# A change to a kernel

A Trainium2 kernel in Tile. Each change is traced through the code before it is run; then its result is given, and at the end why.

## The inputs

From the reference program:

~~~python
D_MODEL = 1024
BATCH = 1
SEQ = 1024
DEPTH = 1
CTX_LEN = 256
GRID_W = 64
EPS = 1e-6
SSD_EXPAND = 2
D_INNER = SSD_EXPAND * D_MODEL
HEAD_DIM = 64
N_HEADS = D_INNER // HEAD_DIM
N_GROUPS = 8
HEADS_PER_GROUP = N_HEADS // N_GROUPS
D_STATE = 128
D_CONV = 5
CHUNK = 128
DT_MIN = 1e-3
DT_MAX = 1e-1
GS = N_GROUPS * D_STATE
CONV_DIM = D_INNER + 2 * GS
FFT_WIDTH = D_MODEL
FFT_GROUPS = 8
FFT_GROUP_DIM = FFT_WIDTH // FFT_GROUPS
N_BRANCH = 2
DT_START = CONV_DIM
Z_START = DT_START + 2 * N_HEADS
FFT_START = Z_START + D_INNER
GATE_START = FFT_START + FFT_WIDTH
IN_WIDTH = GATE_START + N_BRANCH * D_MODEL
SSD_IN_WIDTH = Z_START
D_FF = 256 * ((8 * D_MODEL + 3 * 256 - 1) // (3 * 256))
kernel_name = 'hybrid_ssd_fourier_dit_block'
_first_inputs = setup_inputs
_narrow_inputs = setup_inputs
~~~

The reference program's inputs, by name, type and shape:

~~~text
x: float32 [1, 1024, 1024]
c: float32 [1, 1024]
ctx: float32 [1, 256, 1024]
c_ctx: float32 [1024]
w_ada: float32 [1, 1024, 6144]
b_ada: float32 [1, 6144]
norm1_g: float32 [1, 1024]
w_in: float32 [1, 1024, 9280]
conv_w: float32 [1, 5, 4096]
conv_b: float32 [1, 4096]
dt_bias: float32 [1, 2, 32]
a_log: float32 [1, 2, 32]
d_skip: float32 [1, 32]
ssd_norm_g: float32 [1, 2048]
w_ssd_out: float32 [1, 2048, 1024]
w_fft_out: float32 [1, 1024, 1024]
w_o: float32 [1, 1024, 1024]
norm2_g: float32 [1, 1024]
w_ffn_in: float32 [1, 1024, 5632]
w_ffn_out: float32 [1, 2816, 1024]
final_g: float32 [1024]
~~~

## The kernel

This version passes the check below. Parts that the changes do not touch are left out, as marked.

~~~python
import math
from contextlib import ExitStack
import numpy as np
import concourse.bass as bass
import concourse.tile as tile
from concourse import mybir
F32 = mybir.dt.float32
F32R = mybir.dt.float32r
AF = mybir.ActivationFunctionType
ALU = mybir.AluOpType
PSUM = bass.MemoryType.PSUM
P = 128
D = 1024
KT = D // P
L = 1024
LC = 256
NT = L // P
NTA = (L + LC) // P
NG = 8
HPG = 4
HD = 64
NFF = 22
EPS = 1e-6
V_C, V_CC, V_N1, V_N2, V_BA, V_CW, V_CB, V_SG = 0, 8, 16, 24, 32, 80, 240, 272
NV = 288
def half_cols():
    cols = []
    for i in range(8):
        if i == 0:
            cols.append([0, 1, 2, 3, 32, 63, 62, 61])
        else:
            cols.append([4 * i + q for q in range(4)] + [64 - 4 * i - q for q in range(4)])
    return cols
def tables():
# ... lines 35 to 50 left out
    def stage_c(blk, sign):
# ... lines 52 to 56 left out
        for j, (r, c) in enumerate(outs):
            ci, cn = blk.index(c), blk.index((-c) % 64)
            for q in range(16):
                if sign > 0:
                    t[q * 8 + ci, j] += cas16[neg[r], q]
                    t[q * 8 + cn, j] += cas16[r, q]
                else:
                    t[q * 8 + cn, j] += cas16[neg[r], q]
                    t[q * 8 + ci, j] -= cas16[r, q]
# ... lines 66 to 120 left out
def build(nc, tc, h, o, hook=None, stop=None):
    es = ExitStack()
    with es:
        _build(nc, tc, h, o, hook, stop, es)
def _build(nc, tc, h, o, hook, stop, es):
    def scratch(name, shape):
        t = tc.dram_tile(list(shape), F32, name=name)
        if hook is not None:
            hook(name, t)
        return t
    def pool(name, side="left", bufs=1, space=None):
        kw = {} if space is None else dict(space=space)
        return tc.tile_pool(name=name, bufs=bufs, side=side, reuse_waits="tile", **kw)
    s_x = [scratch(f"s_x{g}", [P, 2, NTA, P]) for g in range(NG)]
# ... lines 135 to 145 left out
    misc = const.tile([P, 6, P], F32, name="misc")
    nc.sync.dma_start(out=misc, in_=h["t_misc"].rearrange("p (a b) -> p a b", b=P))
    ident, tri_f, tri_b, e127, e0, ones = [misc[:, i, :] for i in range(6)]
    vecs = const.tile([P, NV], F32, name="vecs")
    nc.sync.dma_start(out=vecs, in_=h["vecs"])
    nhalf = const.tile([P, 16], F32, name="nhalf")
    nc.vector.memset(nhalf, -0.5)
    onec = const.tile([P, 1], F32, name="onec")
    nc.vector.memset(onec, 1.0 / D)
    ada = const.tile([P, 16, 2], F32, name="ada")
    sc1 = const.tile([P, 2, KT], F32, name="sc1")
    sv = const.tile([P, 2, KT], F32, name="sv")
    svt = const.tile([P, 2 * KT], F32, name="svt")
    ada2 = const.tile([P, 16], F32, name="ada2")
    sc2 = const.tile([P, 8], F32, name="sc2")
    wstack = ExitStack()
    wp = wstack.enter_context(pool("wp", "left"))
    NRAW, NHL = 2, 3
    def wload(src, cols=1024):
        raw = wp.tile([P, 1024], F32, name="wraw", bufs=NRAW)
        nc.sync.dma_start(out=raw[:, :cols], in_=src)
        return wsplit(raw, cols)
    def wsplit(raw, cols=1024):
        hi = wp.tile([P, 1024], F32R, name="whi", bufs=NHL)
        lo = wp.tile([P, 1024], F32R, name="wlo", bufs=NHL)
        nc.scalar.copy(out=hi[:, :cols], in_=raw[:, :cols])
        nc.gpsimd.tensor_tensor(out=lo[:, :cols], in0=raw[:, :cols], in1=hi[:, :cols].bitcast(F32), op=ALU.subtract)
        return hi, lo
    def mm3(ps, a, b, start, stop):
        nc.tensor.matmul(ps, lhsT=a[0], rhs=b[0], start=start, stop=False)
        nc.tensor.matmul(ps, lhsT=a[0], rhs=b[1], start=False, stop=False)
        nc.tensor.matmul(ps, lhsT=a[1], rhs=b[0], start=False, stop=stop)
    def mm3m(dsts, a, start, stop):
        for i, j in ((0, 0), (0, 1), (1, 0)):
            for ps, b in dsts:
                nc.tensor.matmul(ps, lhsT=a[i], rhs=b[j], start=start and (i, j) == (0, 0),
                                 stop=stop and (i, j) == (1, 0))
    right = ExitStack()
    hpool = right.enter_context(pool("hpool", "right"))
    h_hi = [hpool.tile([P, L], F32R, name=f"hhi{k}") for k in range(KT)]
    h_lo = [hpool.tile([P, L], F32R, name=f"hlo{k}") for k in range(KT)]
    dpool = right.enter_context(pool("dpool", "right"))
    dt_all = dpool.tile([P, NTA, 64], F32, name="dt_all")
    a_all = dpool.tile([P, NTA, 64], F32, name="a_all")
    wst_all = dpool.tile([P, NTA, 64], F32, name="wst_all")
    ea_all = dpool.tile([P, NT, 64], F32, name="ea_all")
    decp = dpool.tile([P, 9, 2, 32], F32, name="decp")
    rows = dpool.tile([P, 160], F32, name="rows")
# ... lines 194 to 196 left out
    hc_hi = [hcpool.tile([P, LC], F32R, name=f"hchi{k}") for k in range(KT)]
    hc_lo = [hcpool.tile([P, LC], F32R, name=f"hclo{k}") for k in range(KT)]
    ppm = phA.enter_context(pool("ppm", "left", space=PSUM))
    def in_ps():
        return ppm.tile([P, 512], F32, name="mm", bufs=3)
    def in_k(pss, w, k, ctx):
        sl = slice(k * P, k * P + P)
        dst = [(pss[0], (h_hi[k][:, 0:512], h_lo[k][:, 0:512])), (pss[1], (h_hi[k][:, 512:], h_lo[k][:, 512:]))]
        if ctx:
            dst.append((pss[2][:, :LC], (hc_hi[k], hc_lo[k])))
        mm3m(dst, (w[0][:, sl], w[1][:, sl]), k == 0, k == KT - 1)
    with pool("p0", "right") as p0, pool("pp0", "left", space=PSUM) as pp0:
        nc.vector.tensor_scalar(out=svt, in0=vecs[:, 0:16], scalar1=0.5, scalar2=None, op0=ALU.mult)
        th = p0.tile([P, 16], F32, name="th")
        nc.scalar.activation(out=th, in_=svt, func=AF.Tanh)
        nc.vector.scalar_tensor_tensor(out=sv.rearrange("p a b -> p (a b)"), in0=th, scalar=1.0, in1=svt,
                                       op0=ALU.add, op1=ALU.mult)
        xt = [p0.tile([P, L], F32, name=f"xt{k}") for k in range(KT)]
        ct = p0.tile([P, KT, LC], F32, name="ct")
        wa = {}
        def ada_load(hf, k):
            w = wa[(hf, k)] = p0.tile([P, 2, 512], F32, name="wa", bufs=5)
            nc.sync.dma_start(out=w, in_=h["wada1"][hf, k].rearrange("p (a b) -> p a b", a=2))
        def ada_k(hf, k):
            if (hf, k) not in wa:
                ada_load(hf, k)
            w = wa.pop((hf, k))
            for s in range(2):
                nc.tensor.matmul(gv[hf][s][:2, :], lhsT=sv[:, :, k], rhs=w[:, s, :], start=(k == 0), stop=(k == KT - 1))
        ada_load(0, 0)
        nc.sync.dma_start(out=ct, in_=h["cT"])
        ada_load(0, 1)
        for k in range(KT):
            nc.sync.dma_start(out=xt[k], in_=h["xT"][k])
            if k % 2 and k < 6:
                ada_load(0, 2 + k // 2)
        def sumsq(src, n, name):
            acc = p0.tile([P, n], F32, name=name)
            for k in range(KT):
                sq = acc if k == 0 else p0.tile([P, L], F32, name="sq", bufs=2)[:, :n]
                nc.scalar.activation(out=sq, in_=src(k), func=AF.Square)
                if k:
                    nc.vector.tensor_tensor(out=acc, in0=acc, in1=sq, op=ALU.add)
            return acc
        def rstd(sqacc, nt):
            cps = pp0.tile([P, 512], F32, name="cps", tag="cps", bufs=1)
            for t in range(nt):
                nc.tensor.matmul(cps[:, t:t + 1], lhsT=sqacc[:, t * P:(t + 1) * P], rhs=onec, start=True, stop=True)
            ms = p0.tile([P, 16], F32, name="ms", bufs=2)
            nc.vector.tensor_scalar(out=ms[:, :nt], in0=cps[:, :nt], scalar1=EPS, scalar2=None, op0=ALU.add)
            rs = p0.tile([P, 16], F32, name="rs", bufs=2)
            nc.gpsimd.tensor_tensor(out=rs[:, :nt], in0=ms[:, :nt], in1=nhalf[:, :nt], op=ALU.pow)
            return rs
        def rstd_bcast(rs, t0, nt):
            dg = p0.tile([P, L], F32, name="sq", bufs=2)[:, :512].rearrange("p (a b) -> p a b", b=P)
            for t in range(nt):
                nc.vector.tensor_scalar(out=dg[:, t, :], in0=ident, scalar1=rs[:, t0 + t:t0 + t + 1], scalar2=None, op0=ALU.mult)
            bc = in_ps()
            nc.tensor.matmul(bc[:, :nt * P], lhsT=ones, rhs=dg[:, :nt, :], start=True, stop=True)
            return bc
        def ada_end(hf):
            gr = p0.tile([2, 2, 512], F32, name="gr", bufs=1)
            tp = pp0.tile([P, 512], F32, name="gtr", tag="cps", bufs=1)
            for s in (1, 0):
                nc.scalar.copy(out=gr[:, s, :], in_=gv[hf][1 - s][:2, :])
            for s in (1, 0):
                for q in range(4):
                    nc.tensor.transpose(tp[:, (4 * s + q) * 2:(4 * s + q) * 2 + 2], gr[:, s, q * P:q * P + P], ident[:2, :2])
            for s in (1, 0):
                c0 = 8 * s + 4 * hf
                nc.vector.tensor_tensor(out=ada[:, c0:c0 + 4, :], in0=tp[:, 8 * s:8 * s + 8].rearrange("p (a b) -> p a b", b=2),
                                        in1=vecs[:, V_BA + c0:V_BA + c0 + 4, None].to_broadcast([P, 4, 2]), op=ALU.add)
            ks = slice(4 * hf, 4 * hf + 4)
            nc.vector.scalar_tensor_tensor(out=sc1[:, :, ks], in0=ada[:, 8 + 4 * hf:12 + 4 * hf, :].rearrange("p k b -> p b k"), scalar=1.0,
                                           in1=vecs[:, None, V_N1 + 4 * hf:V_N1 + 4 * hf + 4].to_broadcast([P, 2, 4]),
                                           op0=ALU.add, op1=ALU.mult)
        def normed(k):
            for hf in range(2):
                sl = slice(512 * hf, 512 * hf + 512)
                nc.vector.tensor_tensor(out=xt[k][:, sl], in0=xt[k][:, sl], in1=bcs[hf], op=ALU.mult)
        def modulated(k):
            nc.vector.tensor_scalar(out=xt[k], in0=xt[k], scalar1=sc1[:, 0, k:k + 1], scalar2=ada[:, k, 0:1],
                                    op0=ALU.mult, op1=ALU.add)
            nc.scalar.copy(out=h_hi[k], in_=xt[k])
            nc.vector.tensor_tensor(out=h_lo[k], in0=xt[k], in1=h_hi[k].bitcast(F32), op=ALU.subtract)
            cm = ct[:, k, :]
            nc.vector.tensor_scalar(out=cm, in0=cm, scalar1=sc1[:, 1, k:k + 1], scalar2=ada[:, k, 1:2],
                                    op0=ALU.mult, op1=ALU.add)
            nc.scalar.copy(out=hc_hi[k], in_=cm)
            nc.gpsimd.tensor_tensor(out=hc_lo[k], in0=cm, in1=hc_hi[k].bitcast(F32), op=ALU.subtract)
        gv = [[pp0.tile([P, 512], F32, name="gv", bufs=4) for _ in range(2)] for _ in range(2)]
        with tc.manual_schedule(engines={mybir.EngineType.PE}):
            ada_k(0, 0)
            csq = sumsq(lambda k: ct[:, k, :], LC, "csq")
            rsc = rstd(csq, 2)
            ada_k(0, 1)
            ada_k(0, 2)
            bcc = rstd_bcast(rsc, 0, 2)
            sqacc = sumsq(lambda k: xt[k], L, "sqacc")
            for k in range(KT):
                nc.vector.tensor_tensor(out=ct[:, k, :], in0=ct[:, k, :], in1=bcc[:, :LC], op=ALU.mult)
            for k in range(3, 6):
                ada_k(0, k)
            rs = rstd(sqacc, NT)
            for k in range(6, 8):
                ada_k(0, k)
            bcs = [rstd_bcast(rs, t0, 4) for t0 in (0, 4)]
            for k in range(4):
                normed(k)
            ada_k(1, 0)
            ada_end(0)
            ada_k(1, 1)
            for k in range(4):
                modulated(k)
            for k in range(2, 5):
                ada_k(1, k)
            for k in range(4, KT):
                normed(k)
            w0 = wload(h["wxbc"][0])
            for k in range(5, 8):
                ada_k(1, k)
            pss0 = [in_ps() for _ in range(3)]
            in_k(pss0, w0, 0, True)
            ada_end(1)
            for k in range(4, KT):
                modulated(k)
            for k in range(1, KT):
                in_k(pss0, w0, k, True)
    if hook is not None:
        hook("h_hi", h_hi)
        hook("h_lo", h_lo)
        hook("hc_hi", hc_hi)
        hook("hc_lo", hc_lo)
    if stop == "0":
        phA.close(); right.close()
        wstack.close()
        return
    pa = phA.enter_context(pool("pa", "right"))
    ppa = phA.enter_context(pool("ppa", "left", space=PSUM))
    NPAD = 2
    pads = [pa.tile([P, 1286], F32, name=f"pad{i}") for i in range(NPAD)]
    for pd in pads:
        nc.vector.memset(pd[:, 0:2], 0.0)
        nc.vector.memset(pd[:, 1026:1028], 0.0)
        nc.vector.memset(pd[:, 1284:1286], 0.0)
    cwh = pa.tile([P, 192], F32, name="cwh")
    nc.vector.tensor_scalar(out=cwh, in0=vecs[:, V_CW:V_CW + 192], scalar1=0.5, scalar2=None, op0=ALU.mult)
    cst = {}
    csl = {}
    for nm in ("tr", "mm"):
        ppa.tile([P, 512], F32, name=nm, bufs=2 if nm == "tr" else 3)
    nmm = [0]
    def a_ps(n):
        nmm[0] += 1
        return [ppa.tile([P, 512], F32, name="mm", bufs=3) if nmm[0] % 2 else in_ps() for _ in range(n)]
    def a_transposes(b, part):
        kind = "x" if b < 16 else "b"
        if part == 0:
            cst[b] = pa.tile([P, NTA, P], F32, name="cst", bufs=2)
        q0, nq = ((0, 4), (4, 4), (8, 2))[part]
        tp = ppa.tile([P, 4, P], F32, name="tr", bufs=2)
        for q in range(nq):
            c0 = (q0 + q) * P if q0 < 8 else 1026 + q * P
            nc.tensor.transpose(tp[:, q, :], csl[b][:, c0:c0 + P], ident)
        nc.scalar.copy(out=cst[b][:, q0:q0 + nq, :], in_=tp[:, :nq, :])
        if part == 2:
            nc.sync.dma_start(out=s_x[b // 2][:, b % 2] if kind == "x" else s_bt[b - 16], in_=cst.pop(b))
    def phase_a_block(b):
        kind = "x" if b < 16 else ("b" if b < 24 else "c")
        n = 1024 if kind == "c" else 1282
        if b == 0:
            pss = pss0
        else:
            w = wload(h["wxbc"][b])
            pss = a_ps(2 if kind == "c" else 3)
            for k in range(KT):
                in_k(pss, w, k, kind != "c")
                if k in (1, 3, 5) and 0 <= b - 2 < 24:
                    a_transposes(b - 2, k // 2)
        pd = pads[b % NPAD]
        nc.scalar.copy(out=pd[:, 2:514], in_=pss[0])
        nc.scalar.copy(out=pd[:, 514:1026], in_=pss[1])
        if kind != "c":
            nc.scalar.copy(out=pd[:, 1028:1284], in_=pss[2][:, :LC])
        v = pa.tile([P, 1282], F32, name="cv", bufs=2)
        nc.vector.tensor_scalar(out=v[:, :n], in0=pd[:, 0:n], scalar1=cwh[:, 5 * b:5 * b + 1],
# ... lines 383 to 386 left out
        s_ = pa.tile([P, 1282], F32, name="csl", bufs=3)
        csl[b] = s_
        nc.scalar.activation(out=s_[:, :n], in_=v[:, :n], func=AF.Tanh)
        nc.vector.scalar_tensor_tensor(out=s_[:, :n], in0=s_[:, :n], scalar=1.0, in1=v[:, :n], op0=ALU.add, op1=ALU.mult)
        if kind == "c":
# ... lines 392 to 395 left out
    def ada_step(i):
        piece, k = i // KT, i % KT
        if k == 0:
            ada_acc[0] = pa.tile([P, 1024], F32, name="aacc", bufs=1)
        acc = ada_acc[0]
        w = pa.tile([P, 1024], F32, name="wa2", bufs=2)
        nc.sync.dma_start(out=w, in_=h["wada2"][piece, k])
        if k == 0:
            nc.vector.tensor_scalar(out=acc, in0=w, scalar1=sv[:, 0, 0:1], scalar2=None, op0=ALU.mult)
        else:
            nc.vector.scalar_tensor_tensor(out=acc, in0=w, scalar=sv[:, 0, k:k + 1], in1=acc, op0=ALU.mult, op1=ALU.add)
        if k == KT - 1:
            if piece in (0, 3):
                for q in range(2):
                    row = pa.tile([1, 512], F32, name="grow", bufs=1)
                    cps = ppa.tile([P, 512], F32, name="tr", bufs=2)
                    nc.tensor.matmul(cps[:1, :], lhsT=ones[:, 0:1], rhs=acc[:, 512 * q:512 * q + 512], start=True, stop=True)
                    nc.scalar.copy(out=row, in_=cps[:1, :])
                    nc.sync.dma_start(out=s_g[piece // 3][:, 512 * q:512 * q + 512], in_=row)
            else:
                cps = ppa.tile([P, 512], F32, name="tr", bufs=2)
# ... lines 417 to 420 left out
    def phase_dt():
        raw = pa.tile([P, 512], F32, name="wdraw")
        nc.sync.dma_start(out=raw, in_=h["wdt"])
        whi = pa.tile([P, KT, 64], F32R, name="wdhi")
        wlo = pa.tile([P, KT, 64], F32R, name="wdlo")
        rawv = raw.rearrange("p (a b) -> p a b", b=64)
        nc.scalar.copy(out=whi, in_=rawv)
        nc.gpsimd.tensor_tensor(out=wlo, in0=rawv, in1=whi.bitcast(F32), op=ALU.subtract)
        pss = a_ps(3)
        for k in range(KT):
            mm3m([(pss[0][:64], (h_hi[k][:, 0:512], h_lo[k][:, 0:512])),
                  (pss[1][:64], (h_hi[k][:, 512:], h_lo[k][:, 512:])),
                  (pss[2][:64, :LC], (hc_hi[k], hc_lo[k]))], (whi[:, k, :], wlo[:, k, :]), k == 0, k == KT - 1)
        dT = pa.tile([64, 1282], F32, name="dT", tag="cv", bufs=2)
        nc.scalar.copy(out=dT[:, 0:512], in_=pss[0][:64])
        nc.scalar.copy(out=dT[:, 512:1024], in_=pss[1][:64])
        nc.scalar.copy(out=dT[:, 1024:1280], in_=pss[2][:64, :LC])
        u = pa.tile([P, NTA, 64], F32, name="du")
        for q0 in (0, 5):
            tp = ppa.tile([P, 512], F32, name="tr", bufs=2)
# ... lines 441 to 445 left out
        N = NTA * 64
        T = [pa.tile([P, N], F32, name=f"dt{i}") for i in range(4)]
        e, r, pq, acc = T
        nc.vector.scalar_tensor_tensor(out=e, in0=uf, scalar=-1.0, in1=uf, op0=ALU.mult, op1=ALU.min)
        nc.scalar.activation(out=e, in_=e, func=AF.Exp)
        nc.vector.tensor_scalar(out=r, in0=e, scalar1=2.0, scalar2=None, op0=ALU.add)
        nc.vector.reciprocal(out=r, in_=r)
# ... lines 453 to 461 left out
        ae = pa.tile([P, 64], F32, name="ae")
        nc.scalar.activation(out=ae, in_=rows[:, 64:128], func=AF.Exp)
        da = e.rearrange("p (a b) -> p a b", b=64)
        nc.vector.scalar_tensor_tensor(out=da, in0=dt_all, scalar=-1.0, in1=ae[:, None, :].to_broadcast([P, NTA, 64]),
                                       op0=ALU.mult, op1=ALU.mult)
        for d, tri in ((0, tri_f), (1, tri_b)):
            ps = ppa.tile([P, 512], F32, name="tr", bufs=2)
            nc.tensor.matmul(ps[:, :320], lhsT=tri, rhs=da[:, :, 32 * d:32 * d + 32], start=True, stop=True)
            nc.scalar.copy(out=a_all[:, :, 32 * d:32 * d + 32], in_=ps[:, :320].rearrange("p (a b) -> p a b", b=32))
        ex = acc.rearrange("p (a b) -> p a b", b=64)
        for d, sel in ((0, e127), (1, e0)):
            ps = ppa.tile([P, 512], F32, name="tr", bufs=2)
            nc.tensor.matmul(ps[:, :320], lhsT=sel, rhs=a_all[:, :, 32 * d:32 * d + 32], start=True, stop=True)
            psv = ps[:, :320].rearrange("p (a b) -> p a b", b=32)
            nc.vector.tensor_tensor(out=ex[:, :, 32 * d:32 * d + 32], in0=psv, in1=a_all[:, :, 32 * d:32 * d + 32], op=ALU.subtract)
            order = [8, 9, 0, 1, 2, 3, 4, 5, 6] if d == 0 else [9, 8, 7, 6, 5, 4, 3, 2, 1]
            for i, c_ in enumerate(order):
                nc.scalar.activation(out=decp[:, i, d, :], in_=psv[:, c_, :], func=AF.Exp)
        nc.scalar.activation(out=ex, in_=ex, func=AF.Exp)
        nc.vector.tensor_tensor(out=wst_all, in0=dt_all, in1=ex, op=ALU.mult)
        nc.scalar.activation(out=ea_all, in_=a_all[:, :NT, :], func=AF.Exp)
        ar = pa.tile([64, NT, P], F32, name="ar", tag="cst", bufs=2)
        for q0 in (0, 4):
            tp = ppa.tile([P, 4, P], F32, name="tr", bufs=2)
            for q in range(4):
                nc.tensor.transpose(tp[:64, q, :], a_all[:, q0 + q, :], ident)
            nc.scalar.copy(out=ar[:, q0:q0 + 4, :], in_=tp[:64])
        for d in range(2):
            for g in range(NG):
# ... lines 491 to 508 left out
    for nm, shape, bufs in (("bh", [P, 2, P], 4), ("xwf", [P, 256], 2), ("xwb", [P, 256], 2), ("ust", [P, 256], 2), ("gt", [P, 512], 2)):
        pb.tile(shape, F32, name=nm, bufs=bufs)
    def fill_ps():
        return ppb.tile([P, 512], F32, name="fill", bufs=3)
    zs_of = {}
    def tm_units(wi):
        w = [wload(h["wzf"][wi, kh]) for kh in range(2)]
        for t in range(NT):
            ps = fill_ps()[:, :256]
            for k in range(KT):
                hi, lo = w[k // 4]
                wsl = slice((k % 4) * 256, (k % 4) * 256 + 256)
                tsl = slice(t * P, t * P + P)
                mm3(ps, (h_hi[k][:, tsl], h_lo[k][:, tsl]), (hi[:, wsl], lo[:, wsl]), k == 0, k == KT - 1)
            if wi < NG:
                z = pb.tile([P, 256], F32, name="zs", bufs=11)
                nc.scalar.activation(out=z, in_=ps, func=AF.Tanh, scale=0.5)
                nc.vector.scalar_tensor_tensor(out=z, in0=z, scalar=1.0, in1=ps, op0=ALU.add, op1=ALU.mult)
                zs_of[(wi, t)] = z
            else:
                u = pb.tile([P, 256], F32, name="ust", bufs=2)
                nc.scalar.copy(out=u, in_=ps)
                nc.sync.dma_start(out=s_u[wi - NG][:, t, :], in_=u)
            yield
    def gate_units(j):
        hi, lo = wload(h["wgate"][j])
        pss = [fill_ps() for _ in range(2)]
        for k in range(KT):
            sl = slice(k * P, k * P + P)
            mm3m([(pss[0], (h_hi[k][:, 0:512], h_lo[k][:, 0:512])), (pss[1], (h_hi[k][:, 512:], h_lo[k][:, 512:]))],
                 (hi[:, sl], lo[:, sl]), k == 0, k == KT - 1)
            if k == KT - 1:
                for hf in range(2):
                    gt = pb.tile([P, 512], F32, name="gt", bufs=2)
                    nc.scalar.activation(out=gt, in_=pss[hf], func=AF.Tanh, scale=0.5)
                    nc.sync.dma_start(out=s_gate[j][:, 512 * hf:512 * hf + 512], in_=gt)
            if k % 2 == 1:
# ... lines 546 to 552 left out
    class Group:
        def __init__(self, g):
            self.g = g
            self.hs = slice(4 * g, 4 * g + 4)
            self.xh, self.bh = [None] * 5, [None] * 5
            self.bT, self.cT = [None] * 4, [None] * 4
            self.Sf, self.Sb = [], []
            self.yz = [None] * NT
            self.st = {}
        def load_states(self):
            for q in (4, 0, 3, 1, 2):
                t = pb.tile([P, 2, 2, P], F32, name="xh", bufs=8)
                nc.sync.dma_start(out=t, in_=s_x[self.g][:, :, 2 * q:2 * q + 2, :])
                self.xh[q] = t
                t = pb.tile([P, 2, P], F32, name="bh", bufs=4)
                nc.sync.dma_start(out=t, in_=s_bt[self.g][:, 2 * q:2 * q + 2, :])
                self.bh[q] = t
        def load_bc(self, q):
            self.bT[q] = pb.tile([P, 256], F32, name="bT", bufs=2)
            nc.sync.dma_start(out=self.bT[q], in_=s_bT[self.g][:, 256 * q:256 * q + 256])
            self.cT[q] = pb.tile([P, 256], F32, name="cT", bufs=2)
            nc.sync.dma_start(out=self.cT[q], in_=s_cT[self.g][:, 256 * q:256 * q + 256])
        def X(self, c):
            return self.xh[c // 2][:, :, c % 2, :].rearrange("p a (j e) -> p a j e", e=HD)
        def Xj(self, c, j):
            return self.xh[c // 2][:, j // 2, c % 2, (j % 2) * HD:(j % 2) * HD + HD]
        def Bt(self, c):
            return self.bh[c // 2][:, c % 2, :]
        def state_a(self, i):
            g, cf, cb = self.g, orf[i], orb[i]
            xf = pb.tile([P, 256], F32, name="xwf", bufs=2)
            xb = pb.tile([P, 256], F32, name="xwb", bufs=2)
            nc.vector.tensor_tensor(out=v4(xf), in0=self.X(cf), in1=bc4(wst_all[:, cf, self.hs]), op=ALU.mult)
            nc.gpsimd.tensor_tensor(out=v4(xb), in0=self.X(cb), in1=bc4(wst_all[:, cb, 32 + 4 * g:36 + 4 * g]), op=ALU.mult)
            self.st[i] = (xf, xb)
        def state_b(self, i):
            cf, cb = orf[i], orb[i]
            xf, xb = self.st.pop(i)
            st = ppb.tile([P, 512], F32, name="st", bufs=1)
            nc.tensor.matmul(st[:, 0:256], lhsT=self.Bt(cf), rhs=xf, start=True, stop=True)
            nc.tensor.matmul(st[:, 256:512], lhsT=self.Bt(cb), rhs=xb, start=True, stop=True)
            for d, S in ((0, self.Sf), (1, self.Sb)):
                sn = pb.tile([P, 256], F32, name=f"S{d}", bufs=9)
                sv_ = st[:, 256 * d:256 * d + 256]
                if i == 0:
                    nc.scalar.copy(out=sn, in_=sv_)
                else:
                    nc.gpsimd.tensor_tensor(out=vj(sn), in0=vj(S[-1]), in1=bcj(decp[:, i, d, self.hs]), op=ALU.mult)
                    nc.vector.tensor_tensor(out=sn, in0=sn, in1=sv_, op=ALU.add)
                S.append(sn)
        def y_load(self, c):
            if c % 2 == 0:
                self.load_bc(c // 2)
            abc = pb.tile([P, 2, HPG, P], F32, name="abc", bufs=2)
            nc.sync.dma_start(out=abc.rearrange("p a b c -> p (a b c)"),
                              in_=s_a[self.g, c].rearrange("d j l -> (d j l)")[None, :].broadcast_to([P, 1024]))
            self.abc = abc
        def y_a(self, c):
            g, abc = self.g, self.abc
            csl = slice((c % 2) * P, (c % 2) * P + P)
            cb = ppb.tile([P, 512], F32, name="cb", bufs=1)[:, :P]
            nc.tensor.matmul(cb, lhsT=self.bT[c // 2][:, csl], rhs=self.cT[c // 2][:, csl], start=True, stop=True)
            yo = ppb.tile([P, 512], F32, name="yo", bufs=1)
            nc.tensor.matmul(yo[:, 0:256], lhsT=self.cT[c // 2][:, csl], rhs=self.Sf[1 + c], start=True, stop=True)
            nc.tensor.matmul(yo[:, 256:512], lhsT=self.cT[c // 2][:, csl], rhs=self.Sb[8 - c], start=True, stop=True)
            cbl = pb.tile([P, P], F32, name="cbl", bufs=2)
            cbu = pb.tile([P, P], F32, name="cbu", bufs=2)
            nc.vector.tensor_tensor(out=cbu, in0=cb, in1=tri_b, op=ALU.mult)
            nc.vector.tensor_tensor(out=cbl, in0=cb, in1=tri_f, op=ALU.mult)
            G = pb.tile([P, HPG, P], F32, name="G", bufs=2)
            E = abc[:, 0]
            for j in range(HPG):
                hf_, hb_ = 4 * g + j, 32 + 4 * g + j
                nc.vector.tensor_scalar(out=E[:, j, :], in0=abc[:, 0, j, :], scalar1=a_all[:, c, hf_:hf_ + 1], scalar2=None,
                                        op0=ALU.subtract)
                nc.vector.scalar_tensor_tensor(out=E[:, j, :], in0=abc[:, 1, j, :], scalar=a_all[:, c, hb_:hb_ + 1],
                                               in1=E[:, j, :], op0=ALU.subtract, op1=ALU.min)
            nc.scalar.activation(out=E, in_=E, func=AF.Exp)
            for j in range(HPG):
                hf_, hb_ = 4 * g + j, 32 + 4 * g + j
                nc.scalar.activation(out=G[:, j, :], in_=cbu, func=AF.Copy, scale=dt_all[:, c, hb_:hb_ + 1])
                nc.vector.scalar_tensor_tensor(out=G[:, j, :], in0=cbl, scalar=dt_all[:, c, hf_:hf_ + 1], in1=G[:, j, :],
                                               op0=ALU.mult, op1=ALU.add)
            nc.vector.tensor_tensor(out=G, in0=E, in1=G, op=ALU.mult)
            self.G = G
            y2 = pb.tile([P, 2, HPG, HD], F32, name="y2", bufs=2)
# ... lines 639 to 641 left out
            xd = pb.tile([P, 256], F32, name="xd", bufs=2)
# ... lines 643 to 647 left out
        def y_b(self, c):
            G, xd = self.G, self.xd
            yd = ppb.tile([P, 512], F32, name="yd", bufs=1)[:, :256]
            for j in range(HPG):
                nc.tensor.matmul(yd[:, j * HD:j * HD + HD], lhsT=G[:, j, :], rhs=self.Xj(c, j), start=True, stop=True)
            if c % 2 == 0:
                self.ssq = pb.tile([P, 2], F32, name="ssq", bufs=3)
            yc = pb.tile([P, 256], F32, name="yz", bufs=4)
            nc.vector.tensor_tensor(out=yc, in0=xd, in1=yd, op=ALU.add)
            nc.vector.tensor_tensor(out=yc, in0=yc, in1=zs_of.pop((self.g, c)), op=ALU.mult)
            nc.scalar.activation(out=xd, in_=yc, func=AF.Square, accum_out=self.ssq[:, c % 2:c % 2 + 1])
            self.yz[c] = yc
            if c % 2 == 1:
                ssq = self.ssq
                nc.vector.tensor_scalar(out=ssq, in0=ssq, scalar1=1.0 / 256, scalar2=4 * EPS, op0=ALU.mult, op1=ALU.add)
                rs = pb.tile([P, 2], F32, name="grs", bufs=3)
# ... lines 664 to 666 left out
        def y_c(self, c):
            if c % 2 == 0:
                self.yst = pb.tile([P, 2, 2, P], F32, name="yst", bufs=1)
            tp = ppb.tile([P, 512], F32, name="ytr", bufs=1)
            for hh in range(2):
                nc.tensor.transpose(tp[:, hh * P:hh * P + P], self.yz[c][:, hh * P:hh * P + P], ident)
            for hh in range(2):
                gi = V_SG + 2 * self.g + hh
                nc.scalar.activation(out=self.yst[:, hh, c % 2, :], in_=tp[:, hh * P:hh * P + P], func=AF.Copy,
                                     scale=vecs[:, gi:gi + 1])
            self.yz[c] = None
            if c % 2 == 1:
# ... lines 679 to 681 left out
    def fill_stream():
        yield from tm_units(0)
        jg = 0
        for g in range(NG - 1):
            for _ in range((3, 2, 3, 2, 3, 1, 2)[g]):
                yield from gate_units(jg)
                jg += 1
            if g in (1, 3, 5, 6):
                yield from tm_units(NG + (1, 3, 5, 6).index(g))
            yield from tm_units(g + 1)
    fill = fill_stream()
    nfill = [0]
    def run_fill(n):
        while nfill[0] < n:
            nfill[0] += 1
            try:
                next(fill)
            except StopIteration:
                return
# ... lines 701 to 709 left out
    LAG = 4
    nticks = NG * NT
    groups[0].y_load(0)
    for n in range(nticks + LAG + 1):
# ... lines 714 to 723 left out
        if n < nticks:
# ... lines 725 to 727 left out
            if g + 1 < NG:
                for i in ((c,) if c < 7 else (7, 8)):
                    if i + 1 < 9:
                        groups[g + 1].state_a(i + 1)
# ... lines 732 to 745 left out
    tf = pq.tile([P, 544], F32, name="tf")
    ph, pl = [None] * 8, [None] * 8
    for i in (0, 4, 1, 5, 2, 6, 3, 7):
        ph[i] = pq.tile([P, 16, 33], F32R, name=f"ph{i}")
        pl[i] = pq.tile([P, 16, 33], F32R, name=f"pl{i}")
    xh64 = pq.tile([8, 16, 33], F32R, name="xh64")
    xl64 = pq.tile([8, 16, 33], F32R, name="xl64")
# ... lines 753 to 755 left out
    with pool("pc", "right") as pc, pool("ppc", "left", space=PSUM) as ppc:
        c64 = pc.tile([P, 8, 8], F32, name="c64")
        def stage_c_evac(b0, b1, hi, lo, np_):
            hv = [(hi[:, :, 32], lo[:, :, 32], b0[:np_, 0:16]),
                  (hi[:, :, 0:16].rearrange("p r (i n) -> p r i n", n=4), lo[:, :, 0:16].rearrange("p r (i n) -> p r i n", n=4),
                   b0[:np_, 16:272].rearrange("p (i r n) -> p r i n", r=16, n=4)),
                  (hi[:, :, 16:32].rearrange("p r (i n) -> p r i n", n=4), lo[:, :, 16:32].rearrange("p r (i n) -> p r i n", n=4),
                   b1[:np_, 0:256].rearrange("p (i r n) -> p r i n", r=16, n=4))]
            for a, b, src in hv:
                nc.scalar.copy(out=a, in_=src)
                nc.vector.tensor_tensor(out=b, in0=src, in1=a.bitcast(F32), op=ALU.subtract)
        def stage_c(lhs, kind, np_):
            b0 = ppc.tile([P, 512], F32, name="sc", bufs=4)
            b1 = ppc.tile([P, 512], F32, name="sc", bufs=4)
            nc.tensor.matmul(b0[:np_, 0:80], lhsT=lhs(0), rhs=t_c[kind][0], start=True, stop=True)
            for i in range(1, 8):
                dst = b0[:np_, 16 + 64 * i:80 + 64 * i] if i < 4 else b1[:np_, 64 * (i - 4):64 * (i - 4) + 64]
                nc.tensor.matmul(dst, lhsT=lhs(i), rhs=t_c[kind][1], start=True, stop=True)
            return b0, b1
        for pr in range(4):
            U = pc.tile([P, NT, 256], F32, name="U", bufs=2)
            nc.sync.dma_start(out=U, in_=s_u[pr])
            bt = pc.tile([P, 8, 2, 2, 64], F32, name="bt", bufs=2)
            for gg in range(2):
                at = pc.tile([P, 8, 16, 8], F32, name="at", bufs=2)
                for hf in range(2):
                    ps = ppc.tile([P, 512], F32, name="sab", bufs=4)
# ... lines 783 to 785 left out
                    if hf == 0:
                        nc.scalar.copy(out=at[:, :, 0:8, :], in_=psv)
                    else:
                        nc.vector.tensor_copy(out=at[:, :, 8:16, :], in_=psv)
                for hf in range(2):
                    ps = ppc.tile([P, 512], F32, name="sab", bufs=4)
# ... lines 792 to 795 left out
                    if hf == 0:
                        nc.scalar.copy(out=bt[:, 0:4, :, gg, :], in_=psv)
                    else:
                        nc.vector.tensor_copy(out=bt[:, 4:8, :, gg, :], in_=psv)
            nc.vector.tensor_copy(out=c64[:, :, 2 * pr:2 * pr + 2], in_=bt[:, :, 1, :, 0])
# ... lines 801 to 806 left out
    def mtile(dt=F32):
        return mp.tile([P, 512], dt, name="m", tag="m", bufs=34)
    m1 = [[None, None] for _ in range(KT)]
    with pool("pc2", "right") as pc, pool("ppc2", "left", space=PSUM) as ppc:
        f64 = pc.tile([8, L], F32, name="f64", tag="wfa", bufs=2)
        f64h = pc.tile([8, L], F32R, name="f64h")
        f64l = pc.tile([8, L], F32R, name="f64l")
        nc.sync.dma_start(out=f64, in_=h["wf64"])
        nc.vector.tensor_scalar(out=f64, in0=f64, scalar1=2.0, scalar2=None, op0=ALU.mult)
        nc.vector.tensor_copy(out=f64h, in_=f64)
        nc.vector.tensor_tensor(out=f64l, in0=f64, in1=f64h.bitcast(F32), op=ALU.subtract)
        for jd in range(8):
            ra = pc.tile([P, 1024], F32, name="wfa", bufs=2)
            rb = pc.tile([P, 1024], F32, name="wfb", bufs=2)
# ... lines 821 to 823 left out
            nc.vector.tensor_tensor(out=wraw[:, :512], in0=ra[:, :512], in1=rb[:, :512], op=ALU.add)
            nc.vector.tensor_tensor(out=wraw[:, 512:], in0=ra[:, 512:], in1=rb[:, 512:], op=ALU.subtract)
            hi, lo = wsplit(wraw)
            sp = [ppc.tile([P, 512], F32, name="spq", bufs=7) for _ in range(2)]
            sq = [ppc.tile([P, 512], F32, name="spq", bufs=7) for _ in range(2)]
            rh = lambda t, hf: t[:, 8 * hf:8 * hf + 8, :].rearrange("p a b -> p (a b)")
            for i in range(4):
                sl = slice(i * P, i * P + P)
                mm3m([(sp[hf][:, :264], (rh(ph[i], hf), rh(pl[i], hf))) for hf in range(2)], (hi[:, sl], lo[:, sl]), i == 0, False)
            sl = slice(jd * P, jd * P + P)
            mm3m([(sp[hf][:, :264], (rh(xh64, hf), rh(xl64, hf))) for hf in range(2)], (f64h[:, sl], f64l[:, sl]), False, True)
            for i in range(4):
                sl = slice(512 + i * P, 512 + i * P + P)
                mm3m([(sq[hf][:, :264], (rh(ph[4 + i], hf), rh(pl[4 + i], hf))) for hf in range(2)], (hi[:, sl], lo[:, sl]), i == 0, i == 3)
            sqs = pc.tile([P, 16, 33], F32, name="sqs", bufs=2)
            f = pc.tile([P, 16, 64], F32, name="f", bufs=2)
            spv = []
            for hf in range(2):
                nc.scalar.copy(out=sqs[:, 8 * hf:8 * hf + 8, :], in_=sq[hf][:, :264].rearrange("p (r c) -> p r c", c=33))
                spv.append(sp[hf][:, :264].rearrange("p (r c) -> p r c", c=33))
                nc.vector.tensor_tensor(out=f[:, 8 * hf:8 * hf + 8, 0:33], in0=spv[hf], in1=sqs[:, 8 * hf:8 * hf + 8, :], op=ALU.add)
            nc.vector.tensor_tensor(out=f[:, 0, 63:32:-1], in0=spv[0][:, 0, 1:32], in1=sqs[:, 0, 1:32], op=ALU.subtract)
            nc.vector.tensor_tensor(out=f[:, 15:8:-1, 63:32:-1], in0=spv[0][:, 1:8, 1:32], in1=sqs[:, 1:8, 1:32], op=ALU.subtract)
            nc.vector.tensor_tensor(out=f[:, 8:0:-1, 63:32:-1], in0=spv[1][:, :, 1:32], in1=sqs[:, 8:16, 1:32], op=ALU.subtract)
            gt = pc.tile([P, L], F32, name="gt1", bufs=2)
            nc.sync.dma_start(out=gt, in_=s_gate[8 + jd])
            ff = f.rearrange("p r c -> p (r c)")
            for hf in range(2):
                hs = slice(512 * hf, 512 * hf + 512)
                m1[jd][hf] = mtile()
                nc.vector.scalar_tensor_tensor(out=m1[jd][hf], in0=gt[:, hs], scalar=1.0, in1=ff[:, hs], op0=ALU.add, op1=ALU.mult)
# ... lines 855 to 864 left out
    with pool("pd", "left") as pd_, pool("ppd", "left", space=PSUM) as ppd:
        for kh in range(2):
            if kh == 0:
                pd_.tile([P, L], F32R, name="ylo", bufs=8)
                pd_.tile([P, L], F32, name="gt0", bufs=2)
            ys = []
            for k in range(8):
                raw = pd_.tile([P, L], F32, name="yraw", bufs=2)
                nc.sync.dma_start(out=raw, in_=s_y[8 * kh + k])
                if kh == 0 and k < 2:
                    hi = pd_.tile([P, L], F32R, name=f"yh{k}")
                    lo = pd_.tile([P, L], F32R, name=f"yl{k}")
                else:
                    hi = pd_.tile([P, L], F32R, name="yhi", bufs=8)
                    lo = pd_.tile([P, L], F32R, name="ylo", bufs=8)
                nc.scalar.copy(out=hi, in_=raw)
                nc.vector.tensor_tensor(out=lo, in0=raw, in1=hi.bitcast(F32), op=ALU.subtract)
                ys.append((hi, lo))
            for jd in range(8):
                hi, lo = wload(h["wssd"][jd, kh])
                pss = [ppd.tile([P, 512], F32, name="dm", bufs=6) for _ in range(2)]
                for k in range(8):
                    sl = slice(k * P, k * P + P)
                    mm3m([(pss[hf], (ys[k][0][:, 512 * hf:512 * hf + 512], ys[k][1][:, 512 * hf:512 * hf + 512])) for hf in range(2)],
                         (hi[:, sl], lo[:, sl]), k == 0, k == 7)
                gt = pd_.tile([P, L], F32, name="gt0", bufs=2)
                nc.sync.dma_start(out=gt, in_=s_gate[jd])
                for hf in range(2):
# ... lines 893 to 895 left out
                    if kh == 1:
                        a, b = mtile(F32R), mtile(F32R)
                        nc.scalar.copy(out=a, in_=m1[jd][hf])
                        nc.vector.tensor_tensor(out=b, in0=m1[jd][hf], in1=a.bitcast(F32), op=ALU.subtract)
                        mg[jd][hf] = (a, b)
    if hook is not None:
# ... lines 902 to 906 left out
    def bcast_row(pl_, name, j, scale):
        t = pl_.tile([P, D], F32, name=name)
        nc.sync.dma_start(out=t, in_=h["grow"][j:j + 1, :].broadcast_to([P, D]))
        if j < 2:
            u = pl_.tile([P, D], F32, name=name + "r")
            nc.sync.dma_start(out=u, in_=s_g[j].broadcast_to([P, D]))
            nc.vector.tensor_tensor(out=t, in0=t, in1=u, op=ALU.add)
        if scale != 1.0:
            nc.vector.tensor_scalar(out=t, in0=t, scalar1=scale, scalar2=None, op0=ALU.mult)
        return t
    rE = ExitStack()
    hp = rE.enter_context(pool("hp", "right"))
    h2 = [hp.tile([P, KT, 512], F32, name=f"h2{hf}") for hf in range(2)]
    opB11, opB21 = [None] * 4, [None] * 4
    def msplit(src, e=0):
        a, b = mtile(F32R), mtile(F32R)
        nc.scalar.copy(out=a, in_=src)
        (nc.gpsimd if e else nc.vector).tensor_tensor(out=b, in0=src, in1=a.bitcast(F32), op=ALU.subtract)
        return a, b
    with pool("pe", "left") as pe, pool("ppe", "left", space=PSUM) as ppe:
        g1bc = bcast_row(pe, "g1bc", 0, 0.5)
        ssq = pe.tile([P, NT, 2], F32, name="essq")
        xx = {}
        for dh in range(2):
            ds_ = slice(512 * dh, 512 * dh + 512)
            wo = []
            for k in range(KT):
                raw = pe.tile([P, 512], F32, name="wor", bufs=2)
                nc.sync.dma_start(out=raw, in_=h["wo"][k][:, ds_])
                hi = pe.tile([P, 512], F32R, name="woh", bufs=10)
                lo = pe.tile([P, 512], F32R, name="wol", bufs=10)
                nc.scalar.copy(out=hi, in_=raw)
                nc.gpsimd.tensor_tensor(out=lo, in0=raw, in1=hi.bitcast(F32), op=ALU.subtract)
                wo.append((hi, lo))
            for t in range(NT):
                hf, tt = t // 4, t % 4
                ts_ = slice(tt * P, tt * P + P)
                ps = ppe.tile([P, 512], F32, name="em", bufs=4)
                for k in range(KT):
                    mm3(ps, (mg[k][hf][0][:, ts_], mg[k][hf][1][:, ts_]), wo[k], k == 0, k == KT - 1)
                xr = pe.tile([P, 512], F32, name="xr", bufs=2)
                nc.sync.dma_start(out=xr, in_=h["xN"][t][:, ds_])
                x_ = pe.tile([P, 512], F32, name=f"xx{dh}", bufs=8 if dh == 0 else 2)
                nc.vector.tensor_tensor(out=x_, in0=ps, in1=g1bc[:, ds_], op=ALU.mult)
                nc.vector.tensor_tensor(out=x_, in0=x_, in1=xr, op=ALU.add)
                nc.sync.dma_start(out=s_xn[t][:, ds_], in_=x_)
                nc.scalar.activation(out=xr, in_=x_, func=AF.Square, accum_out=ssq[:, t, dh:dh + 1])
                xx[(t, dh)] = x_
                if dh == 0:
                    continue
                ms = pe.tile([P, 2], F32, name="ems", bufs=2)
# ... lines 958 to 960 left out
                for q in range(2):
                    nc.vector.tensor_scalar(out=xx[(t, q)], in0=xx[(t, q)], scalar1=ms[:, 1:2], scalar2=None, op0=ALU.mult)
                    tp = ppe.tile([P, 4, P], F32, name="etr", bufs=4)
                    for i in range(4):
                        nc.tensor.transpose(tp[:, i, :], xx[(t, q)][:, i * P:i * P + P], ident)
                    for i in range(4):
                        k = 4 * q + i
                        if i % 2:
                            nc.scalar.activation(out=h2[hf][:, k, ts_], in_=tp[:, i, :], func=AF.Identity,
                                                 scale=sc2[:, k:k + 1], bias=sh2[:, k:k + 1])
                        else:
                            nc.vector.tensor_scalar(out=h2[hf][:, k, ts_], in0=tp[:, i, :], scalar1=sc2[:, k:k + 1],
                                                    scalar2=sh2[:, k:k + 1], op0=ALU.mult, op1=ALU.add)
# ... lines 974 to 980 left out
    def tsplit(src, e=0):
        a = mp2.tile([P, 512], F32R, name="m2", tag="m2", bufs=24)
        b = mp2.tile([P, 512], F32R, name="m2", tag="m2", bufs=24)
        nc.scalar.copy(out=a, in_=src)
        (nc.gpsimd if e else nc.vector).tensor_tensor(out=b, in0=src, in1=a.bitcast(F32), op=ALU.subtract)
        return a, b
    opB22, opT1, opT2, opT3, opT4 = [[None] * 4 for _ in range(5)]
# ... lines 988 to 992 left out
    for i in range(4):
        b11, b21, b12, b22 = qd(i)
        tt3[i] = fa.tile([P, 512], F32, name="wt", bufs=5)
        nc.vector.tensor_tensor(out=tt3[i], in0=b22, in1=b12, op=ALU.subtract)
        opT3[i] = tsplit(tt3[i], i % 2)
    for i in range(4):
        b11, b21, b12, b22 = qd(i)
        nc.vector.tensor_tensor(out=b12, in0=b12, in1=b11, op=ALU.subtract)
        opT1[i] = tsplit(b12, i % 2)
    for i in range(4):
        b11, b21, b12, b22 = qd(i)
        nc.vector.tensor_tensor(out=b22, in0=b22, in1=b12, op=ALU.subtract)
        opT2[i] = tsplit(b22, i % 2)
    for i in range(4):
        b11, b21, b12, b22 = qd(i)
        nc.vector.tensor_tensor(out=b21, in0=b21, in1=b22, op=ALU.subtract)
        opT4[i] = msplit(b21, i % 2)
    rE.close()
    def opsplit(src, e):
        a = fa.tile([P, 512], F32R, name="oph", bufs=8)
        b = fa.tile([P, 512], F32R, name="opl", bufs=8)
        nc.scalar.copy(out=a, in_=src)
        (nc.gpsimd if e else nc.vector).tensor_tensor(out=b, in0=src, in1=a.bitcast(F32), op=ALU.subtract)
        return a, b
    def product(ps, a, b):
        for i in range(4):
            sl = slice(i * P, i * P + P)
            mm3(ps, (a[0][:, sl], a[1][:, sl]), b[i], i == 0, i == 3)
    with pool("fb", "right") as fb, pool("ppf", "left", space=PSUM) as ppf:
        def ft():
            return fb.tile([P, 512], F32, name="fe", bufs=8)
        for j in range(NFF):
            rg = fa.tile([P, 1024], F32, name="fraw", bufs=3)
            nc.sync.dma_start(out=rg, in_=h["wfi"][j])
            ru = fa.tile([P, 1024], F32, name="fraw", bufs=3)
            nc.sync.dma_start(out=ru, in_=h["wfi"][NFF + j])
            a11, a12, a21, a22 = rg[:, :512], rg[:, 512:], ru[:, :512], ru[:, 512:]
            w1, w2, w3, w4 = [fa.tile([P, 512], F32, name="wt", bufs=5) for _ in range(4)]
            p1, p2, p3, p4, p5, p6, p7 = [ppf.tile([P, 512], F32, name="fp", bufs=8) for _ in range(7)]
# ... lines 1032 to 1060 left out
    with pool("pg", "right") as pg, pool("ppg", "left", space=PSUM) as ppg:
# ... lines 1062 to 1064 left out
        def g_ops(hf, k):
            raw = fa.tile([P, 1024], F32, name="fraw", bufs=3)
            nc.sync.dma_start(out=raw, in_=h["wfo"][k])
            sr = fa.tile([P, 512], F32, name="wt", bufs=5)
            nc.sync.dma_start(out=sr, in_=s_s[k][:, 512 * hf:512 * hf + 512])
            return msplit(sr), [opsplit(raw[:, 512 * d:512 * d + 512], 1) for d in range(2)]
        for hf in range(2):
            acc = [[ppg.tile([P, 512], F32, name="gm", bufs=8) for _ in range(2)] for _ in range(4)]
            def g_mm(t, k, op):
                (a, b), w = op
                sl = slice(t * P, t * P + P)
                for d in range(2):
                    mm3(acc[t][d], (a[:, sl], b[:, sl]), w[d], k == 0, k == NFF - 1)
            NL = 3
# ... lines 1079 to 1083 left out
            for t in range(4):
# ... lines 1085 to 1087 left out
                xx = pg.tile([P, D], F32, name="gx", bufs=2)
                nc.sync.dma_start(out=xx, in_=s_xn[tg])
                yy = pg.tile([P, D], F32, name="gy", bufs=2)
                ssq = pg.tile([P, 4], F32, name="gssq", bufs=2)
# ... lines 1092 to 1104 left out
def kernel(**inputs):
    import concourse.bacc as bacc
    from concourse.bass_utils import run_bass_kernel_spmd
    arrays = layout(**{k: np.asarray(v) for k, v in inputs.items()})
    nc = bacc.Bacc("TRN2", target_bir_lowering=False, num_devices=1)
    h = {k: nc.dram_tensor(f"in_{k}", v.shape, mybir.dt.from_np(v.dtype), kind="ExternalInput").ap() for k, v in arrays.items()}
    o = nc.dram_tensor("out_y", (NT, P, D), F32, kind="ExternalOutput").ap()
    with tile.TileContext(nc, schedule_with_timeline_sim=True) as tc:
        build(nc, tc, h, o)
    r = run_bass_kernel_spmd(nc, [{f"in_{k}": v for k, v in arrays.items()}], core_ids=[0])
    y = np.asarray(r.results[0]["out_y"])
    return y.reshape(1, L, D)
~~~

## The check

Each version is built for the chip and then run in the instruction-level simulator with its race detector on. The run must end, and the outputs must be finite and agree with the reference within bounds. A version can fail by a data race, a semaphore race, a deadlock, NaN or inf, wrong values, a read of memory that it has not written, or a refusal by the build. The simulator fills memory that was never written with NaN and refuses most reads of bytes that still belong to an earlier tile. Tile gives a tile its slot at its first write; tiles of one tag take their slots in the order in which the code first writes them, while other ready work may be reordered; a deadlock over slots is found when the kernel is built.

## Change 1, to the kernel above

~~~diff
--- before.py
+++ after.py
@@ -251,7 +251,7 @@
             dg = p0.tile([P, L], F32, name="sq", bufs=2)[:, :512].rearrange("p (a b) -> p a b", b=P)
             for t in range(nt):
                 nc.vector.tensor_scalar(out=dg[:, t, :], in0=ident, scalar1=rs[:, t0 + t:t0 + t + 1], scalar2=None, op0=ALU.mult)
-            bc = in_ps()
+            bc = in_ps() if nt < 4 else pp0.tile([P, 512], F32, name="bc", bufs=2)
             nc.tensor.matmul(bc[:, :nt * P], lhsT=ones, rhs=dg[:, :nt, :], start=True, stop=True)
             return bc
         def ada_end(hf):
@@ -275,16 +275,22 @@
                 sl = slice(512 * hf, 512 * hf + 512)
                 nc.vector.tensor_tensor(out=xt[k][:, sl], in0=xt[k][:, sl], in1=bcs[hf], op=ALU.mult)
         def modulated(k):
-            nc.vector.tensor_scalar(out=xt[k], in0=xt[k], scalar1=sc1[:, 0, k:k + 1], scalar2=ada[:, k, 0:1],
-                                    op0=ALU.mult, op1=ALU.add)
-            nc.scalar.copy(out=h_hi[k], in_=xt[k])
-            nc.vector.tensor_tensor(out=h_lo[k], in0=xt[k], in1=h_hi[k].bitcast(F32), op=ALU.subtract)
+            sc, sh = sc1[:, 0, k:k + 1], ada[:, k, 0:1]
+            if k < 4:
+                nc.vector.tensor_scalar(out=xt[k], in0=xt[k], scalar1=sc, scalar2=sh, op0=ALU.mult, op1=ALU.add)
+                nc.scalar.copy(out=h_hi[k], in_=xt[k])
+                nc.vector.tensor_tensor(out=h_lo[k], in0=xt[k], in1=h_hi[k].bitcast(F32), op=ALU.subtract)
+            else:
+                for hf in range(2):
+                    sl = slice(512 * hf, 512 * hf + 512)
+                    nc.vector.scalar_tensor_tensor(out=xt[k][:, sl], in0=xt[k][:, sl], scalar=sc, in1=bcs[hf], op0=ALU.mult, op1=ALU.mult)
+                nc.scalar.activation(out=h_hi[k], in_=xt[k], func=AF.Identity, bias=sh)
+                nc.vector.scalar_tensor_tensor(out=h_lo[k], in0=xt[k], scalar=sh, in1=h_hi[k].bitcast(F32), op0=ALU.add, op1=ALU.subtract)
             cm = ct[:, k, :]
-            nc.vector.tensor_scalar(out=cm, in0=cm, scalar1=sc1[:, 1, k:k + 1], scalar2=ada[:, k, 1:2],
-                                    op0=ALU.mult, op1=ALU.add)
+            nc.scalar.activation(out=cm, in_=cm, func=AF.Identity, scale=sc1[:, 1, k:k + 1], bias=ada[:, k, 1:2])
             nc.scalar.copy(out=hc_hi[k], in_=cm)
             nc.gpsimd.tensor_tensor(out=hc_lo[k], in0=cm, in1=hc_hi[k].bitcast(F32), op=ALU.subtract)
-        gv = [[pp0.tile([P, 512], F32, name="gv", bufs=4) for _ in range(2)] for _ in range(2)]
+        gv = [[pp0.tile([P, 512], F32, name="gv", bufs=2) for _ in range(2)] for _ in range(2)]
         with tc.manual_schedule(engines={mybir.EngineType.PE}):
             ada_k(0, 0)
             csq = sumsq(lambda k: ct[:, k, :], LC, "csq")
@@ -310,8 +316,6 @@
                 modulated(k)
             for k in range(2, 5):
                 ada_k(1, k)
-            for k in range(4, KT):
-                normed(k)
             w0 = wload(h["wxbc"][0])
             for k in range(5, 8):
                 ada_k(1, k)
~~~

### Trace

1. The diff, in order.
 - `rstd_bcast`: `bc` stays `in_ps()` (tag "mm", 3 banks) for `nt < 4`. For `nt == 4` it is a new pp0 tag "bc" with 2 banks.
 - `modulated`, x part: k < 4 is unchanged. For k ≥ 4 there are two half-width `scalar_tensor_tensor` with `in1=bcs[hf]` from PSUM, an Identity activation into `h_hi[k]`, and a `scalar_tensor_tensor` into `h_lo[k]`.
 - `modulated`, context part: the affine on `cm` moves from Vector to Scalar.
 - `gv`: four tiles as before, now with `bufs=2`.
 - Body: the loop `normed(k)` for k = 4..7 is removed.

2. PSUM banks. Each tile is `[P, 512]` F32, which is 2048 bytes, one bank. Before: mm 3 + cps 1 (`gtr` carries `tag="cps"`) + gv 4 = 8. After: mm 3 + cps 1 + gv 2 + bc 2 = 8. The Trainium skill gives 8 banks per partition, so it fits exactly. `ppa` (tr 2, mm 3) opens after the `with` over pp0 ends, and with ppm's 3 it again makes 8. No new SBUF tile appears.

3. Does `gv` with two slots block? The first writes in code order are gv[0][0] and gv[0][1] at `ada_k(0, 0)`, then gv[1][0] and gv[1][1] at `ada_k(1, 0)`. The list comprehension's four tile() calls take no slots. So the first pair holds both slots until its last reader, and the second pair waits for that at `ada_k(1, 0)`.
 The last reader is `nc.scalar.copy(out=gr[:, s, :], in_=gv[hf][1 - s][:2, :])` in `ada_end(0)`, which the code writes after `ada_k(1, 0)`. PE is in manual order: `ada_k(0, 6..7)`, the two broadcasts, `ada_k(1, 0)`, then the transposes of `ada_end(0)`.

4. Is there a cycle in that inversion? The release of gv[0][0] and gv[0][1] needs the matmuls of `ada_k(0, 0..7)`, all earlier on PE, and the two Scalar copies. Those copies write `gr`, `bufs=1`, whose first tile is free at hf = 0. They read only gv[0]. Nothing in them waits for a PE instruction at or after `ada_k(1, 0)`.
 Only PE is named in `engines={mybir.EngineType.PE}`, so Scalar's copies are ready work that can be scheduled while PE's head lacks a slot. The transposes read `gr`, not `gv`, so they are no accessors of the releasing tiles. The chain is PE matmuls, Scalar copies, `ada_k(1, 0)`, transposes: a line, costing only a stall.

5. Could Scalar be stuck before those copies? Scalar work written earlier is the Tanh for `sv`, the squares of `csq` and `sqacc`, none needing `ada_k(1, ·)`. Square tiles use tag "sq", two slots shared with `dg`. The `dg` tiles of `bcs` are read by the broadcast matmuls that precede `ada_k(1, 0)` on PE. The later Scalar copies of `modulated(0)` depend on `ada_end(0)` and are not ready ahead of it.
 The `wa` slots (5): `ada_load(1, 0)` is the ninth load and reuses the slot of the fourth, consumed by `ada_k(0, 3)`, earlier on PE. The second `gr` waits on transposes of hf = 0, and `ada_end(1)` copies come after `ada_k(1, 7)`. That closes too.

6. Accumulation in the reused gv banks: `start=(k == 0)` for each s, each tile in its own bank. The start matmul clears the written-bits of its bank and quadrant, so hf = 0's sums do not leak into hf = 1. The copies of hf = 0 precede it by the slot wait.

7. Lifetime of `bcs`. Two tiles, tag "bc", two slots, no third request: `rstd_bcast(rsc, 0, 2)` has nt = 2 and takes "mm". Readers are `normed(0..3)` and now `modulated(4..7)`. PE: broadcasts for t0 = 0 and 4 write them once and no later matmul targets them. `modulated(4)` is the last part of the `with` body apart from the `in_k` matmuls, so pp0 is still open.
 `pss0` takes three mm slots: two never used by then, plus the one of `bcc`, whose readers are eight Vector multiplies on `ct` written before `rstd(sqacc, NT)`. Those need no later PE work. Previously `pss0` needed the slots of `bcs`; had those stayed in "mm", `in_k(pss0, w0, 0, True)` would have waited for `modulated(7)`, which waits on `ada_end(1)` behind it. The move to "bc" removes this.

8. PE order around the later reads: `in_k(..., 0)` needs `h_hi[0]`, from `modulated(0)`, needing `ada_end(0)`, earlier. Then `ada_end(1)` transposes; `modulated(4..7)` gets its scalars; `in_k` k = 1..3 have operands, k = 4..7 wait on Vector and Scalar. No backward edge.

9. Scalars written before their read: k = 4 reads `sc1[:, 0, 4:5]` and `ada[:, 4, 0:1]`. `ada_end(1)` writes `ada` at c0 = 12 and c0 = 4 (columns 4..7, 12..15) and `sc1[:, :, 4:8]`. k = 7 is in range. For k < 4, c0 = 0 and 8 and `ks = 0:4` serve.

10. Values for k ≥ 4. Old: (x·b)·sc + sh. New: the first STT gives (x·sc)·b, halves 0:512 and 512:1024 with bcs[0] and bcs[1], together the full 1024. `h_hi` = F32R of (x + sh); Scalar computes func(scale·in + bias) with scale 1. `h_lo` = (x + sh) − h_hi. Hi plus lo is the modulated x up to rounding. Does a later reader want the shifted `xt[k]`? `xt` belongs to p0 and only `normed`, `sumsq` and `modulated` read it; the sum of squares was taken before the scaling. The removed `normed(4..7)` multiply by `bcs` is exactly the one folded in, once and not twice.

11. Legality. The first STT has one PSUM tensor input, `bcs[hf]`; the Vector limit is one from PSUM. Output and `in0` are the same bytes elementwise, same range. `sc` and `sh` are `[P, 1]` fp32 scalars. Identity with `bias=` and `scale=` operands appears in the h2 evacuation; F32R output on Scalar is what `nc.scalar.copy` to `h_hi` writes. The second STT writes F32R with a bitcast `in1`. All operands start at partition 0, so the different-quadrant hang of two SBUF inputs has no condition here.

12. Context: `cm` in place on Scalar, scale `sc1[:, 1, k:k + 1]`, bias `ada[:, k, 1:2]`, the same operands as the Vector form. Reads of `cm` after it are the Scalar copy and the GpSimd subtract; Tile's access tracking supplies the waits. GpSimd touches SBUF only.

13. Weighing. The riskiest new access is `ada_k(1, 0)` writing a gv slot still awaited by code written later. It is closed by the copy into `gr`, which depends only on earlier PE work and runs on an engine outside the manual order. The bc banks fit at exactly eight, and the arithmetic is equivalent. The forecast is a pass, with residual doubt on how the builder treats the inverted gv release.

Verdict before the run: it passes the check (chance of passing: 88 in 100).

### Result

The version passed the check.

## Why change 1 passed

A near version deadlocked:

~~~text
DeadlockException: Deadlock detected!
Tile whi_1025 (needed by I-1027, InstTensorCopy from kernel.py::171) is waiting for a slot of tag 'whi' (without tag= or offset=, a tile's tag is its name) of pool 'wp' (bufs=3); all of that tag's slots are held by whi_457, whi_630, whi_911.
Tile wraw_1251 (needed by I-1252, InstDMACopy from kernel.py::166) is waiting for a slot of tag 'wraw' (without tag= or offset=, a tile's tag is its name) of pool 'wp' (bufs=2); all of that tag's slots are held by wraw_1023, wraw_1137.
[cut]
~~~

From that version to this one:

~~~diff
--- before.py
+++ after.py
@@ -252,5 +252,5 @@
             for t in range(nt):
                 nc.vector.tensor_scalar(out=dg[:, t, :], in0=ident, scalar1=rs[:, t0 + t:t0 + t + 1], scalar2=None, op0=ALU.mult)
-            bc = in_ps()
+            bc = in_ps() if nt < 4 else pp0.tile([P, 512], F32, name="bc", bufs=2)
             nc.tensor.matmul(bc[:, :nt * P], lhsT=ones, rhs=dg[:, :nt, :], start=True, stop=True)
             return bc
@@ -291,5 +291,5 @@
             nc.scalar.copy(out=hc_hi[k], in_=cm)
             nc.gpsimd.tensor_tensor(out=hc_lo[k], in0=cm, in1=hc_hi[k].bitcast(F32), op=ALU.subtract)
-        gv = [[pp0.tile([P, 512], F32, name="gv", bufs=4) for _ in range(2)] for _ in range(2)]
+        gv = [[pp0.tile([P, 512], F32, name="gv", bufs=2) for _ in range(2)] for _ in range(2)]
         with tc.manual_schedule(engines={mybir.EngineType.PE}):
             ada_k(0, 0)
~~~

The change makes `modulated(4..7)` the last readers of `bcs[hf]`, and those readers need `ada_end(1)`, whose transposes stand on PE after `in_k(pss0, w0, 0, True)`. That first `in_k` writes all three tiles of `pss0`, which take tag "mm" with `bufs=3`. With `bc = in_ps()` for every call, as in the near version, the two tiles of `bcs` still hold two of those three slots. PE, in manual order, would wait at `in_k` for slots that only work behind it can free.

The line that prevents this is `bc = in_ps() if nt < 4 else pp0.tile([P, 512], F32, name="bc", bufs=2)`. Only `bcc` stays in "mm", and its readers need no later PE work. The two banks come from `gv` at `bufs=2`, so the sum is 3 + 1 + 2 + 2 = 8.

The near run's message, as printed, names `whi` and `wraw` full in pool `wp`. That is likely the backlog behind the stuck `in_k`: the weights wait for matmuls that never issue. No line of the printed part names "mm". The rule comes from the code and Tile's slot rule.

On a chip. No chip run of this version is shown, and a pass in the simulator leaves that open.

The trace in hindsight. The forecast was right. Step 7 decided it: it gave the cycle that `bcs` in "mm" would cause and the line that removes it. Steps 3 to 5 closed the `gv` inversion.

False: step 7, "`modulated(4)` is the last part of the `with` body apart from the `in_k` matmuls"; the last part is the loop over `modulated(4)` to `modulated(7)`.

Step 2's banks recount to 8. The pass settles the doubt about the inverted `gv` release.

To carry over. When a change moves the last read of a PSUM tile behind later work of a manually ordered PE, check whether a PE instruction before that work needs a slot of the same tag. Count the banks again if the tile gets its own tag.
